# A change to a kernel

A Trainium2 kernel in Tile. Each change is traced through the code before it is run; then its result is given, and at the end why.

## The inputs

From the reference program:

~~~python
D_MODEL = 1024
BATCH = 1
SEQ = 1024
DEPTH = 2
HEAD_DIM = 64
A_HEADS = 4
A_QK_DIM = HEAD_DIM // 2
B_HEADS = 6
B_PATTERNS = ((128, 1), (512, 4), (2048, 16))
C_HEADS = 6
C_KV_HEADS = 2
C_HALF_WINDOW = 128
C_BLOCK = 128
Q_BLOCK = 128
N_ATTN_HEADS = A_HEADS + B_HEADS + C_HEADS
FFN_HIDDEN = -(-(8 * D_MODEL) // (3 * 256)) * 256
LN_EPS = 1e-5
NEG = -1e30
A_Q = A_HEADS * 2 * A_QK_DIM
A_K = A_HEADS * 2 * A_QK_DIM
A_V = A_HEADS * HEAD_DIM
B_Q = B_HEADS * HEAD_DIM
B_K = B_HEADS * HEAD_DIM
B_V = B_HEADS * HEAD_DIM
C_Q = C_HEADS * HEAD_DIM
C_K = C_KV_HEADS * HEAD_DIM
C_V = C_KV_HEADS * HEAD_DIM
IN_SPLITS = (A_Q, A_K, A_V, B_Q, B_K, B_V, C_Q, C_K, C_V)
IN_WIDTH = A_Q + A_K + A_V + B_Q + B_K + B_V + C_Q + C_K + C_V
VALUE_SLOTS = (2, 5, 8)
kernel_name = "hybrid_diff_dilated_swa_deepnorm_encoder"
_drawn_inputs = setup_inputs
def setup_inputs(seed: int = 0) -> dict:
    key = jax.random.key(seed)
    ks = jax.random.split(key, 13)
    beta = (8 * DEPTH) ** -0.25
    f32 = jnp.float32
    x = jax.random.normal(ks[0], (BATCH, SEQ, D_MODEL), f32)
    c = jax.random.normal(ks[1], (BATCH, D_MODEL), f32)
    w_ada = jax.random.normal(ks[2], (DEPTH, D_MODEL, 6 * D_MODEL), f32) * (0.1 * D_MODEL ** -0.5)
    b_ada = 0.02 * jax.random.normal(ks[3], (DEPTH, 6 * D_MODEL), f32)
    col_scale = np.ones((IN_WIDTH,), np.float32)
    off = 0
    for i, w in enumerate(IN_SPLITS):
        if i in VALUE_SLOTS:
            col_scale[off:off + w] = beta
        off += w
    w_in = jax.random.normal(ks[4], (DEPTH, D_MODEL, IN_WIDTH), f32) * (D_MODEL ** -0.5) * jnp.asarray(col_scale)
    lam = 0.1 * jax.random.normal(ks[5], (DEPTH, 4, A_QK_DIM), f32)
    subln_g = 1.0 + 0.02 * jax.random.normal(ks[6], (DEPTH, HEAD_DIM), f32)
    sink = 0.5 * jax.random.normal(ks[7], (DEPTH, C_HEADS), f32)
    w_out = jax.random.normal(ks[8], (DEPTH, D_MODEL, D_MODEL), f32) * (D_MODEL ** -0.5) * beta
    ln_g = 1.0 + 0.02 * jax.random.normal(ks[9], (DEPTH, 2, D_MODEL), f32)
    ln_b = 0.02 * jax.random.normal(ks[10], (DEPTH, 2, D_MODEL), f32)
    w_gu = jax.random.normal(ks[11], (DEPTH, D_MODEL, 2 * FFN_HIDDEN), f32) * (D_MODEL ** -0.5) * beta
    w_down = jax.random.normal(ks[12], (DEPTH, FFN_HIDDEN, D_MODEL), f32) * (FFN_HIDDEN ** -0.5) * beta
    return {"x": x, "c": c, "w_ada": w_ada, "b_ada": b_ada, "w_in": w_in, "lam": lam,
            "subln_g": subln_g, "sink": sink, "w_out": w_out, "ln_g": ln_g, "ln_b": ln_b,
            "w_gu": w_gu, "w_down": w_down}
def setup_inputs(seed=0):
    import zlib
    import numpy as np
    out = dict(_drawn_inputs(seed))
    spreads = {}
    factors = {'b_ada': 2.805, 'subln_g': 8.0, 'sink': 28.276}
    for name, (base, spread) in spreads.items():
        noise = np.random.default_rng([zlib.crc32(name.encode()), seed]).standard_normal(out[name].shape)
        drawn = base * np.exp(spread * noise) if base else spread * noise
        out[name] = __import__('jax').numpy.asarray(drawn.astype(out[name].dtype))
    for name, factor in factors.items():
        out[name] = (out[name] * factor).astype(out[name].dtype)
    return out
~~~

## The kernel

This version passes the check below. Parts that the changes do not touch are left out, as marked.

~~~python
import math
from contextlib import ExitStack
import numpy as np
import concourse.bass as bass
import concourse.tile as tile
from concourse import mybir
F32 = mybir.dt.float32
F32R = mybir.dt.float32r
F16 = mybir.dt.float16
BF16 = mybir.dt.bfloat16
I32 = mybir.dt.int32
AF = mybir.ActivationFunctionType
ALU = mybir.AluOpType
PSUM = bass.MemoryType.PSUM
DRAM = bass.MemoryType.DRAM
T = 1024
D = 1024
P = 128
NCH = 8
FH = 2816
NF = FH // P
DEPTH = 2
EPS = 1e-5
ALPHA = (2 * DEPTH) ** 0.25
BIG = 1e30
SLOPES = [float(np.float32(2.0 ** (-8.0 * i / 16))) for i in range(1, 17)]
SL_C = SLOPES[:6]
SL_A = SLOPES[6:10]
SL_B = SLOPES[10:]
C_ID, C_QS, C_BLK, C_D, C_DC = 0, 128, 136, 138, 138 + 1920
# ... lines 31 to 33 left out
C_ALL = C_I2 + 512
def const_table():
    p = np.arange(P)[:, None]
    t = np.zeros((P, C_ALL), np.float32)
    t[:, C_ID:C_ID + P] = np.eye(P)
# ... lines 39 to 41 left out
    for j in range(3):
        for r in range(2):
            t[64 * r:64 * r + 64, C_QS + 2 + j] = -(64 ** -0.5) / SL_B[2 * j + r]
            t[64 * r:64 * r + 64, C_QS + 5 + j] = -(64 ** -0.5) / SL_C[2 * j + r]
    t[:64, C_BLK] = 1.0 / 64
    t[64:, C_BLK + 1] = 1.0 / 64
    t[:, C_D:C_D + 1920] = np.abs(np.arange(1920)[None] - 896 - p)
    d = np.abs(p + 128 - np.arange(384)[None])
    t[:, C_DC:C_DC + 384] = np.where(d <= 128, d, BIG)
    d = np.abs(p + 64 - np.arange(256)[None])
    t[:, C_D1:C_D1 + 256] = np.where(d <= 64, d, BIG)
    for jt in range(2):
        d = np.abs(p + 128 * jt - np.arange(256)[None])
        n = (d <= 64).astype(int) + (d % 4 == 0)
        t[:, C_D23 + 256 * jt:C_D23 + 256 * jt + 256] = np.where(n > 0, 4.0 * d, BIG)
        t[:, C_I2 + 256 * jt:C_I2 + 256 * jt + 256] = n == 2
    return t
class Trunk:
    def __init__(self, ctx, tc, x, c, w_ada, b_ada, w_in, lam, subln_g, sink, w_out, ln_g, ln_b, w_gu, w_down, ct, out):
# ... lines 61 to 64 left out
        pool = lambda n, **k: ctx.enter_context(tc.tile_pool(name=n, bufs=1, **k))
        self.cp = pool("const")
        self.sb = pool("work")
        self.reg = None
        self.ps = pool("ps", space=PSUM)
        self.dr = pool("scratch", space=DRAM)
        self.n = 0
        self.pending = []
    BUFS = dict(H=16, O=16, X=8, E=3, raw=3, wh=2, wl=2, ST=4, BE=8, tab=1, V1=2, V2=2, bias=1, S=2, TA=2, MM=2)
    def t(self, tag, shape=(P, 1024), dt=F32):
        self.n += 1
        pool = self.ps if tag in ("S", "TA", "MM") else self.reg if tag in ("H", "BE", "tab", "V1", "V2", "bias") else self.sb
        return pool.tile(list(shape), dt, tag=tag, name=f"{tag}_{self.n}", bufs=self.BUFS[tag])
    def region(self):
        if self.reg is not None:
            self.reg.release()
        self.n += 1
        self.reg = self.tc.alloc_tile_pool(name=f"reg{self.n}", bufs=1, side="right", reuse_waits="tile")
    def small(self, shape, tag, bufs=2, dt=F32):
        self.n += 1
        return self.sb.tile(list(shape), dt, tag=tag, name=f"{tag}_{self.n}", bufs=bufs)
    def const(self, shape, name, dt=F32):
        return self.cp.tile(list(shape), dt, tag=name, name=name)
    def split(self, hi, lo, src):
        self.nc.scalar.copy(hi, src)
        self.nc.vector.tensor_tensor(out=lo, in0=src, in1=hi.bitcast(F32), op=ALU.subtract)
    def setup(self):
# ... lines 92 to 105 left out
        nc.sync.dma_start(crow, self.c.rearrange("o (k p) -> (o k) p", p=P))
        ps = self.t("MM", (P, 512))
        nc.tensor.transpose(ps[:, :NCH], crow, self.ident[:NCH, :NCH])
        self.csil = self.const([P, NCH], "csil")
        nc.scalar.activation(self.csil, ps[:, :NCH], AF.Silu)
        self.vec, self.der, self.lamneg, self.sinkb, self.subg = [], [], [], [], []
        for l in range(DEPTH):
            rows = self.t("E", (80, P))
            nc.sync.dma_start(rows[0:48], self.b_ada[l].rearrange("(j p) -> j p", p=P))
            nc.sync.dma_start(rows[48:64], self.ln_g[l].rearrange("i (k p) -> (i k) p", p=P))
            nc.sync.dma_start(rows[64:80], self.ln_b[l].rearrange("i (k p) -> (i k) p", p=P))
            ps = self.t("MM", (P, 512))
            nc.tensor.transpose(ps[:, :80], rows, self.ident[:80, :80])
            v = self.const([P, 80], f"vec{l}")
            nc.vector.tensor_copy(v, ps[:, :80])
            self.vec.append(v)
            self.der.append(self.const([P, 48], f"der{l}"))
            linit = 0.8 - 0.6 * math.exp(-0.3 * l)
            g0 = self.const([P, 1], f"subg{l}")
# ... lines 125 to 144 left out
            self.lamneg.append(ln)
    def mod_block(self, l, b, tag="ST"):
        nc = self.nc
        acc = self.t(tag, (P, 512))
        for k in range(NCH):
            raw = self.t(tag, (P, 512))
            nc.sync.dma_start(raw, self.w_ada[l, k * P:(k + 1) * P, b * 512:(b + 1) * 512])
            if k == 0:
                nc.vector.tensor_scalar(out=acc, in0=raw, scalar1=self.csil[:, 0:1], scalar2=None, op0=ALU.mult)
            else:
                nc.vector.scalar_tensor_tensor(out=acc, in0=raw, scalar=self.csil[:, k:k + 1], in1=acc, op0=ALU.mult, op1=ALU.add)
        self.pending.append((l, b, acc))
    def mod_finish(self):
        for a in self.pending:
            self.mod_columns(*a)
        self.pending = []
    def mod_columns(self, l, b, acc):
        nc = self.nc
        ps = self.t("MM", (P, 512))
# ... lines 164 to 173 left out
    def load_w(self, src, kt):
        nc = self.nc
        wh, wl = self.t("wh", dt=F32R), self.t("wl", dt=F32R)
        for k in range(0, kt, 4):
            n = min(4, kt - k)
            raw = self.t("raw", (P, 512))
            nc.sync.dma_start(raw[:, :n * P].rearrange("p (k m) -> p k m", m=P), src[k * P:(k + n) * P].rearrange("(k p) m -> p k m", p=P))
            with self.tc.high_priority():
                self.split(wh[:, k * P:(k + n) * P], wl[:, k * P:(k + n) * P], raw[:, :n * P])
        return [a[:, :kt * P].rearrange("p (k m) -> p k m", m=P) for a in (wh, wl)]
    def proj(self, ps, w, a, half):
        nc = self.nc
        wh, wl = w
        sl = slice(half * 512, half * 512 + 512)
        n = len(a)
        for k, (ah, al) in enumerate(a):
            nc.tensor.matmul(ps, wh[:, k], ah[:, sl], start=k == 0, stop=False)
            nc.tensor.matmul(ps, wh[:, k], al[:, sl], start=False, stop=False)
            nc.tensor.matmul(ps, wl[:, k], ah[:, sl], start=False, stop=k == n - 1)
    def rsqrt(self, v, w):
        nc = self.nc
        y = self.small([P, w], "rsy", 2)
        nc.vector.tensor_scalar(out=y.bitcast(I32), in0=v.bitcast(I32), scalar1=-0.5, scalar2=1597463007.0, op0=ALU.mult, op1=ALU.add)
        for _ in range(3):
            a = self.small([P, w], "rsa", 2)
            nc.vector.tensor_tensor(out=a, in0=y, in1=y, op=ALU.mult)
            nc.vector.scalar_tensor_tensor(out=a, in0=a, scalar=-0.5, in1=v, op0=ALU.mult, op1=ALU.mult)
            z = self.small([P, w], "rsy", 2)
            nc.vector.scalar_tensor_tensor(out=z, in0=a, scalar=1.5, in1=y, op0=ALU.add, op1=ALU.mult)
            y = z
        return y
    def modulate(self, X, H, l, b, half):
        nc = self.nc
        sl = slice(half * 512, half * 512 + 512)
        d = self.der[l]
        for k in range(NCH):
            h = self.t("ST", (P, 512))
            nc.gpsimd.tensor_scalar(out=h, in0=X[k][:, sl], scalar1=d[:, (b + 1) * 8 + k:(b + 1) * 8 + k + 1],
                                    scalar2=d[:, b * 8 + k:b * 8 + k + 1], op0=ALU.mult, op1=ALU.add)
            self.split(H[k][0][:, sl], H[k][1][:, sl], h)
    def add_sum(self, acc, X, d, half):
        sl = slice(half * 512, half * 512 + 512)
        if d == 1:
            acc.append(self.t("ST", (P, 512)))
            self.nc.gpsimd.tensor_tensor(out=acc[0], in0=X[0][:, sl], in1=X[1][:, sl], op=ALU.add)
        elif d > 1:
            self.nc.gpsimd.tensor_tensor(out=acc[0], in0=acc[0], in1=X[d][:, sl], op=ALU.add)
    def layer_norm(self, X, l, i, half, acc):
        nc = self.nc
        sl = slice(half * 512, half * 512 + 512)
        gv = self.vec[l][:, 48 + 8 * i:56 + 8 * i]
        bv = self.vec[l][:, 64 + 8 * i:72 + 8 * i]
        mean = self.t("S", (P, 512))
        nc.tensor.matmul(mean, self.mean1.to_broadcast([P, P]), acc[0], start=True, stop=True)
        sums = []
        for k in (0, 4, 1, 5, 2, 6, 3, 7):
            nc.vector.tensor_tensor(out=X[k][:, sl], in0=X[k][:, sl], in1=mean, op=ALU.subtract)
            sq = self.t("ST", (P, 512))
            nc.scalar.activation(sq, X[k][:, sl], AF.Square)
            if k % 4 == 0:
                sums.append(sq)
            else:
                g = k // 4
                (nc.vector if g else nc.gpsimd).tensor_tensor(out=sums[g], in0=sums[g], in1=sq, op=ALU.add)
        var = self.t("S", (P, 512))
        for b in range(4):
            for g in range(2):
                nc.tensor.matmul(var[:, b:b + 1], sums[g][:, b * P:(b + 1) * P], self.mean1[:, 0:1], start=g == 0, stop=g == 1)
        v = self.small([P, 4], "var")
        nc.vector.tensor_scalar(out=v, in0=var[:, :4], scalar1=EPS / ALPHA ** 2, scalar2=None, op0=ALU.add)
        r = self.rsqrt(v, 4)
        rb = self.t("S", (P, 512))
        for b in range(4):
            nc.tensor.matmul(rb[:, b * P:(b + 1) * P], r[:, b:b + 1].to_broadcast([P, P]), self.ident, start=True, stop=True)
        for k in range(NCH):
            xs = X[k][:, sl]
            nc.vector.scalar_tensor_tensor(out=xs, in0=xs, scalar=gv[:, k:k + 1], in1=rb, op0=ALU.mult, op1=ALU.mult)
            nc.scalar.activation(xs, xs, AF.Identity, bias=bv[:, k:k + 1])
    def group_a(self, l, H, outs):
# ... lines 253 to 261 left out
        keep = self.dr.tile([4, 2, P, T], F32, name=f"ka{self.n}", tag=f"ka{self.n}")
        VT = [[self.t("O", dt=F32R).rearrange("p (b h c) -> p b h c", b=4, h=2) for _ in range(2)] for _ in range(2)]
        for half in range(2):
# ... lines 265 to 292 left out
        for j in range(2):
            V = VT[j]
            stacks = []
            for m in range(4):
                Q, K = self.t("X", dt=F32R), self.t("X", dt=F32R)
# ... lines 298 to 303 left out
            for r in range(2):
                a = 2 * j + r
                m_a = SL_A[a]
                for g in range(4):
                    pt = [[self.t("O", dt=F32R).rearrange("p (k q) -> p k q", q=256) for _ in range(2)] for _ in range(2)]
                    for qi in range(2):
# ... lines 310 to 312 left out
                        for m in range(2):
                            Q, K = stacks[2 * r + m]
                            S = self.t("S")
# ... lines 316 to 349 left out
            for half in range(2):
# ... lines 351 to 367 left out
                self.split(oh[:, sl], ol[:, sl], raw[:, sl])
    def project_bc(self, l, H, kqk, kv):
        nc = self.nc
        for j in (9, 12, 13, 0, 3, 6, 10, 1, 4, 7, 11, 2, 5, 8):
            yield
            wt = self.load_w(self.w_in[l][:, 768 + j * P:768 + (j + 1) * P], NCH)
            q = self.qs[:, 2 + j:3 + j] if j < 3 else self.qs[:, j - 4:j - 3] if 9 <= j < 12 else None
            for half in range(2):
                sl = slice(half * 512, half * 512 + 512)
                ps = self.t("MM", (P, 512))
                self.proj(ps, wt, H, half)
                if 6 <= j < 9 or j == 13:
                    jv = 3 if j == 13 else j - 6
                    vt, vs = self.t("ST", (P, 512)), self.t("ST", (P, 512))
                    nc.scalar.copy(vt, ps)
                    ps = self.t("MM", (P, 512))
                    for b in range(4):
                        nc.tensor.transpose(ps[:, b * P:(b + 1) * P], vt[:, b * P:(b + 1) * P], self.ident)
                    nc.scalar.copy(vs, ps)
                    nc.sync.dma_start(kv[jv, sl].rearrange("(b p) f -> p b f", p=P), vs.rearrange("p (b f) -> p b f", f=P))
                    continue
                jq = j if j < 6 else j - 3
                hi, lo = self.t("ST", (P, 512), F32R), self.t("ST", (P, 512), F32R)
                if q is not None:
                    nc.scalar.mul(hi, ps, q)
                    nc.vector.scalar_tensor_tensor(out=lo, in0=ps, scalar=q, in1=hi.bitcast(F32), op0=ALU.mult, op1=ALU.subtract)
                else:
                    self.split(hi, lo, ps)
                nc.sync.dma_start(kqk[jq, 0, :, sl], hi.bitcast(F32))
                nc.sync.dma_start(kqk[jq, 1, :, sl], lo.bitcast(F32))
    def fetch(self, src, tag="X"):
        t = self.t(tag)
        self.nc.sync.dma_start(t, src)
        return t
    def stack_q(self, src, r, tag):
        out = []
        for u in range(2):
            t = self.t(tag, dt=F32R)
            self.nc.sync.dma_start(t.bitcast(F32), src[u, 64 * r:64 * r + 64].rearrange("(o p) t -> o p t", o=1).to_broadcast([2, 64, T]))
            out.append(t)
        return out
    def stack_k(self, src, r, tag):
        t = self.t(tag, dt=F32R)
        self.nc.sync.dma_start(t.bitcast(F32), src[:, 64 * r:64 * r + 64])
        return t
    def scores(self, out, Q, K):
        self.nc.tensor.matmul(out, Q[0], K, start=True, stop=False)
        self.nc.tensor.matmul(out, Q[1], K, start=False, stop=True)
    def transpose_pv(self, av, e, blocks, r, flip, opened=False, last=False):
        nc = self.nc
        ps = self.t("TA", (P, 512))
        pt = self.t("ST", (P, 512))
        for b, (v, c0, c1) in enumerate(blocks):
            nc.tensor.transpose(ps[:c1 - c0, b * P:b * P + P], e[:, c0:c1], self.ident)
        cp = nc.scalar.copy if flip else nc.vector.tensor_copy
        if all(c1 - c0 == P for _, c0, c1 in blocks):
            cp(pt[:, :len(blocks) * P], ps[:, :len(blocks) * P])
        else:
            for b, (v, c0, c1) in enumerate(blocks):
                cp(pt[:c1 - c0, b * P:b * P + P], ps[:c1 - c0, b * P:b * P + P])
        for b, (v, c0, c1) in enumerate(blocks):
            kk = slice(0, c1 - c0)
            nc.tensor.matmul(av, v[kk], pt[kk, b * P:b * P + P], start=b == 0 and not opened,
                             stop=b == len(blocks) - 1 and (last or not opened))
    def groups_bc(self, l, kqk, kv):
        nc = self.nc
        tab = self.t("tab", (P, 1664))
        nc.sync.dma_start(tab, self.ct[:, C_DC:C_DC + 1664])
        self.dc, self.d1, self.d23, self.i2 = tab[:, 0:384], tab[:, 384:640], tab[:, 640:1152], tab[:, 1152:1664]
        vc = self.fetch(kv[3].rearrange("(b p) f -> p b f", p=P)).rearrange("p (b f) -> p b f", f=P)
        kc, V = {}, {}
        O = [(self.t("O", dt=F32R), self.t("O", dt=F32R)) for _ in range(6)]
        S = {}
        for h in range(8):
            if h >= 2:
                self.b_values(l, h - 2, V[(h - 2) // 2], O[(h - 2) // 2], *S[h - 2])
            if h < 6:
                if h % 2 == 0:
                    V[h // 2] = self.b_load(kv[h // 2])
                S[h] = self.b_scores(l, h, kqk)
                if l == 0:
                    self.mod_finish()
                    self.mod_block(0, 4 + h, "raw")
                    if h == 5:
                        self.mod_finish()
                        self.mod_block(0, 10, "raw")
            if 1 <= h < 7:
                self.c_head(l, h - 1, kqk, kc, vc, O[3 + (h - 1) // 2])
        if l == 0:
            self.mod_finish()
            self.mod_block(0, 11, "raw")
            self.mod_finish()
        return O
    def c_head(self, l, h, kqk, kc, vc, O):
        nc = self.nc
        j, r, kv, m_h = h // 2, h % 2, h // 3, SL_C[h]
        fr = slice(64 * r, 64 * r + 64)
        if kv not in kc:
            kc[kv] = self.stack_k(kqk[9], kv, "X")
        Q = self.stack_q(kqk[6 + j], r, "E")
        mn, ls = self.small([P, 8], "Cmn"), self.small([P, 8], "Cls")
        sk, rc = self.small([P, 8], "Csk"), self.small([P, 8], "Crc")
        nsk = self.small([P, 1], "Cns")
        nc.vector.tensor_scalar(out=nsk, in0=self.sinkb[l][:, h:h + 1], scalar1=-1.0, scalar2=None, op0=ALU.mult)
        for half in range(2):
            av = self.t("MM", (P, 512))
            es = []
            for i2 in (2 * half, 2 * half + 1):
                S = self.t("S").rearrange("p (u k) -> p u k", u=2)
                e = self.t(("wh", "wl")[i2 % 2], (P, 2, 384))
                es.append(e)
                for u in range(2):
                    i = i2 * 2 + u
                    k0, k1 = max(0, i - 1) * P, min(8, i + 2) * P
                    c0 = k0 - (i - 1) * P
                    cs = slice(c0, c0 + k1 - k0)
                    self.scores(S[:, u, cs], [q[:, i * P:(i + 1) * P] for q in Q], kc[kv][:, k0:k1])
                    nc.vector.tensor_tensor_reduce(out=e[:, u, cs], in0=S[:, u, cs], in1=self.dc[:, cs], op0=ALU.add, op1=ALU.min,
                                                   scale=m_h, scalar=nsk, accum_out=mn[:, i:i + 1])
                    nc.scalar.activation(e[:, u, cs], e[:, u, cs], AF.Exp, bias=mn[:, i:i + 1], scale=-1.0, accum_out=ls[:, i:i + 1])
            ii = slice(4 * half, 4 * half + 4)
            nc.scalar.activation(sk[:, ii], mn[:, ii], AF.Exp, bias=self.sinkb[l][:, h:h + 1])
            nc.vector.tensor_tensor(out=sk[:, ii], in0=sk[:, ii], in1=ls[:, ii], op=ALU.add)
            nc.vector.reciprocal(rc[:, ii], sk[:, ii])
            for i in range(4 * half, 4 * half + 4):
                e = es[i // 2 - 2 * half][:, i % 2]
                bl = [b for b in range(3) if 0 <= i - 1 + b < 8]
                cs = slice(bl[0] * P, bl[-1] * P + P)
                nc.gpsimd.tensor_scalar(out=e[:, cs], in0=e[:, cs], scalar1=rc[:, i:i + 1], scalar2=1.0, op0=ALU.mult, op1=ALU.mult)
                self.transpose_pv(av[fr, (i % 4) * P:(i % 4 + 1) * P], e,
                                  [(vc[:, i - 1 + b, 64 * kv:64 * kv + 64], b * P, b * P + P) for b in bl], r, i % 2)
            sl = slice(half * 512, half * 512 + 512)
            self.split(O[0][fr, sl], O[1][fr, sl], av[fr])
    def b_load(self, kv):
        nc = self.nc
        V1 = self.t("V1", (P, 9, P))
        nc.sync.dma_start(V1[0:64, 0], kv[0:64])
        nc.sync.dma_start(V1[:, 1:8], kv[64:960].rearrange("(b p) f -> p b f", p=P))
        nc.sync.dma_start(V1[0:64, 8], kv[960:1024])
        V2 = self.t("V2", (P, 2, 4, P))
        for jt in range(2):
            nc.sync.dma_start(V2[:, jt], kv[512 * jt:512 * jt + 512].rearrange("(p c) f -> p c f", c=4))
        return V1, V2
    def b_scores(self, l, h, kqk):
        nc = self.nc
        j, r, m_h = h // 2, h % 2, SL_B[h]
        own = self.small([P, 2, 8, 2], "Bst", 3)
        Q = self.stack_q(kqk[j], r, "X")
        K = self.stack_k(kqk[3 + j], r, "X")
        qc = [q.rearrange("f (j p c) -> f c j p", j=2, c=4) for q in Q]
        kcl = K.rearrange("f (j c) -> f c j", c=4)
        bias = self.t("bias", (P, 512))
        nc.vector.scalar_tensor_tensor(out=bias, in0=self.i2, scalar=-math.log(2.0) / m_h, in1=self.d23, op0=ALU.mult, op1=ALU.add)
        E1, E2 = [], []
        for g in range(2):
            S = self.t("S").rearrange("p (u k) -> p u k", u=4)
            e = self.t("BE").rearrange("p (u k) -> p u k", u=4)
            E1.append(e)
            for u in range(4):
                i = 4 * g + u
                k0, k1 = max(0, i * P - 64), min(T, i * P + 192)
                cs = slice(k0 - i * P + 64, k1 - i * P + 64)
                self.scores(S[:, u, cs], [q[:, i * P:(i + 1) * P] for q in Q], K[:, k0:k1])
                nc.vector.tensor_tensor_reduce(out=e[:, u, cs], in0=S[:, u, cs], in1=self.d1[:, cs], op0=ALU.add, op1=ALU.min,
                                               scale=m_h, scalar=BIG, accum_out=own[:, 0, i, 0:1])
                nc.scalar.activation(e[:, u, cs], e[:, u, cs], AF.Exp, bias=own[:, 0, i, 0:1], scale=-1.0, accum_out=own[:, 0, i, 1:2])
        for jt in range(2):
            S = self.t("S").rearrange("p (u k) -> p u k", u=4)
            e = self.t("BE").rearrange("p (u k) -> p u k", u=4)
            E2.append(e)
            for c in range(4):
                u = 4 * jt + c
                self.scores(S[:, c], [q[:, c, jt] for q in qc], kcl[:, c])
                nc.vector.tensor_tensor_reduce(out=e[:, c], in0=S[:, c], in1=bias[:, jt * 256:jt * 256 + 256], op0=ALU.add, op1=ALU.min,
                                               scale=m_h, scalar=BIG, accum_out=own[:, 1, u, 0:1])
                nc.scalar.activation(e[:, c], e[:, c], AF.Exp, bias=own[:, 1, u, 0:1], scale=-1.0, accum_out=own[:, 1, u, 1:2])
        oth = self.small([P, 2, 8, 2], "Bso", 3)
        ex = self.dr.tile([2, T, 2], F32, name=f"bx{l}{h}", tag=f"bx{l}{h}")
        nat = lambda s: ex[s].rearrange("(i p) s -> p i s", p=P)
        cls = lambda s, jt: ex[s, 512 * jt:512 * jt + 512].rearrange("(p c) s -> p c s", c=4)
        nc.sync.dma_start(nat(0), own[:, 0])
        for jt in range(2):
            nc.sync.dma_start(cls(1, jt), own[:, 1, 4 * jt:4 * jt + 4])
        nc.sync.dma_start(oth[:, 0], nat(1))
        for jt in range(2):
            nc.sync.dma_start(oth[:, 1, 4 * jt:4 * jt + 4], cls(0, jt))
        return E1, E2, own, oth
    def b_values(self, l, h, V, O, E1, E2, own, oth):
        nc = self.nc
        V1, V2 = V
        r = h % 2
        fr = slice(64 * r, 64 * r + 64)
        a, b = own, oth
        M = self.small([P, 2, 8], "BM", 1)
        nc.vector.tensor_tensor(out=M, in0=a[:, :, :, 0], in1=b[:, :, :, 0], op=ALU.min)
        w = self.small([P, 2, 2, 8], "Bw", 1)
        nc.vector.tensor_tensor(out=w[:, 0], in0=M, in1=a[:, :, :, 0], op=ALU.subtract)
        nc.vector.tensor_tensor(out=w[:, 1], in0=M, in1=b[:, :, :, 0], op=ALU.subtract)
        nc.scalar.activation(w, w, AF.Exp)
        t1, t2 = self.small([P, 2, 8], "Bt1", 1), self.small([P, 2, 8], "Bt2", 1)
        nc.vector.tensor_tensor(out=t1, in0=w[:, 0], in1=a[:, :, :, 1], op=ALU.mult)
        nc.vector.tensor_tensor(out=t2, in0=w[:, 1], in1=b[:, :, :, 1], op=ALU.mult)
        nc.vector.tensor_tensor(out=t1, in0=t1, in1=t2, op=ALU.add)
        nc.vector.reciprocal(t2, t1)
        fac = self.small([P, 2, 8], "Bf")
        nc.vector.tensor_tensor(out=fac, in0=t2, in1=w[:, 0], op=ALU.mult)
        for half in range(2):
            sl = slice(half * 512, half * 512 + 512)
            av = self.t("MM", (P, 512))
            nc.tensor.matmul(av[fr], self.zero, self.zero[:, 0:1].to_broadcast([1, 512]), start=True, stop=False)
            cls = av[fr].rearrange("f (p c) -> f c p", c=4)
            for lay in (0, 1):
                for q in range(4):
                    i = 4 * half + q
                    e = (E2 if lay else E1)[half][:, q]
                    c0, c1 = (0, 256) if lay else (64 if i == 0 else 0, 192 if i == 7 else 256)
                    nc.gpsimd.tensor_scalar(out=e[:, c0:c1], in0=e[:, c0:c1], scalar1=fac[:, lay, i:i + 1], scalar2=1.0, op0=ALU.mult, op1=ALU.mult)
                    vs = [V2[:, 0, q, fr], V2[:, 1, q, fr]] if lay else [V1[:, i, fr], V1[:, i + 1, fr]]
                    self.transpose_pv(cls[:, q] if lay else av[fr, q * P:(q + 1) * P], e, [(vs[0], c0, 128), (vs[1], 128, c1)], r, q % 2, True, lay == 1 and q == 3)
            self.split(O[0][fr, sl], O[1][fr, sl], av[fr])
    def residual(self, X, l, b, d, half, ps):
        sl = slice(half * 512, half * 512 + 512)
        self.nc.vector.scalar_tensor_tensor(out=X[d][:, sl], in0=ps, scalar=self.der[l][:, b * 8 + d:b * 8 + d + 1], in1=X[d][:, sl], op0=ALU.mult, op1=ALU.add)
    def new_h(self):
        return [(self.t("H", dt=F32R), self.t("H", dt=F32R)) for _ in range(NCH)]
    def gate(self, l, f, H, halves, sg, hid):
        nc = self.nc
        wg = self.load_w(self.w_gu[l][:, f * P:(f + 1) * P], NCH)
        for half in halves:
            ps = self.t("MM", (P, 512))
            self.proj(ps, wg, H, half)
            nc.scalar.activation(sg[:, half * 512:half * 512 + 512], ps, AF.Silu)
        wu = self.load_w(self.w_gu[l][:, FH + f * P:FH + (f + 1) * P], NCH)
        for half in halves:
            sl = slice(half * 512, half * 512 + 512)
            ps = self.t("TA", (P, 512))
            self.proj(ps, wu, H, half)
            nc.vector.tensor_tensor(out=sg[:, sl], in0=ps, in1=sg[:, sl], op=ALU.mult)
            self.split(hid[0][:, sl], hid[1][:, sl], sg[:, sl])
    def down(self, l, fs, hid, X, halves, acc=None):
        for d in range(NCH):
            wd = self.load_w(self.w_down[l][fs[0] * P:(fs[-1] + 1) * P, d * P:(d + 1) * P], len(fs))
            for half in halves:
                S = self.t("S", (P, 512))
                self.proj(S, wd, hid, half)
                self.residual(X, l, 5, d, half, S)
                if acc is not None:
                    self.add_sum(acc, X, d, half)
    GROUPS = ((0, 4), (4, 8), (8, 11), (11, 14), (14, 18), (18, 22))
    def ffn(self, l, X, H, norm):
        groups = [list(range(a, b)) for a, b in self.GROUPS]
        new = lambda: (self.t("O", dt=F32R), self.t("O", dt=F32R))
        for n, fs in enumerate(groups):
            last = n == len(groups) - 1
            hid = [new() for _ in fs]
            if n == 0 or last:
                for half in range(2):
                    for f, h in zip(fs, hid):
                        self.gate(l, f, H, (half,), self.t("E"), h)
                    if last:
                        if half:
                            norm[1]()
                        acc = []
                        self.down(l, fs, hid, X, (half,), acc)
                        norm[0](half, acc)
                if not last:
                    self.down(l, fs, hid, X, (0, 1))
            else:
                for f, h in zip(fs, hid):
                    self.gate(l, f, H, (0, 1), self.t("E"), h)
                self.mod_finish()
                self.down(l, fs, hid, X, (0, 1))
            if l + 1 < DEPTH and n < 4:
                for b in range(3 * n, min(12, 3 * n + 3)):
                    self.mod_block(l + 1, b)
    def output(self, X, half):
        nc = self.nc
        for i in range(4 * half, 4 * half + 4):
            o = self.t("O")
            for kh in range(2):
                ps = self.t("TA", (P, 512))
                for b in range(4):
                    k = kh * 4 + b
                    nc.tensor.transpose(ps[:, b * P:(b + 1) * P], X[k][:, i * P:(i + 1) * P], self.ident)
                (nc.scalar.copy if kh else nc.vector.tensor_copy)(o[:, kh * 512:kh * 512 + 512], ps)
            nc.sync.dma_start(self.out[0, i * P:(i + 1) * P, :], o)
    def run(self):
        nc = self.nc
        self.setup()
        X = [self.t("X") for _ in range(NCH)]
        for i in range(NCH):
            st = self.t("O")
            nc.sync.dma_start(st, self.x[0, i * P:(i + 1) * P, :])
            for kh in range(2):
                ps = self.t("TA", (P, 512))
                for b in range(4):
                    k = kh * 4 + b
                    nc.tensor.transpose(ps[:, b * P:(b + 1) * P], st[:, k * P:(k + 1) * P], self.ident)
                for b in range(4):
                    k = kh * 4 + b
                    (nc.scalar.copy if b % 2 else nc.vector.tensor_copy)(X[k][:, i * P:(i + 1) * P], ps[:, b * P:(b + 1) * P])
        for b in (2, 3, 0, 1):
            self.mod_block(0, b)
            self.mod_finish()
        self.region()
        H = self.new_h()
        for half in range(2):
            self.modulate(X, H, 0, 0, half)
        for l in range(DEPTH):
            xk = self.dr.tile([NCH, P, T], F32, name=f"xk{l}", tag=f"xk{l}")
            for k in range(NCH):
                nc.sync.dma_start(xk[k], X[k])
            O = []
            kqk = self.dr.tile([10, 2, P, T], F32, name=f"kqk{l}", tag=f"kqk{l}")
            kv = self.dr.tile([4, T, P], F32, name=f"kv{l}", tag=f"kv{l}")
            ga, gb = self.group_a(l, H, O), self.project_bc(l, H, kqk, kv)
            for u, _ in enumerate(ga):
                if u % 7 in (0, 2, 4):
                    next(gb, None)
            for _ in gb:
                pass
            self.region()
            O += self.groups_bc(l, kqk, kv)
            X = [self.fetch(xk[k], "X") for k in range(NCH)]
            self.region()
            H = self.new_h()
            for half in range(2):
                acc = []
                for d in range(NCH):
                    wt = self.load_w(self.w_out[l][:, d * P:(d + 1) * P], NCH)
                    ps = self.t("MM", (P, 512))
                    self.proj(ps, wt, O, half)
                    self.residual(X, l, 2, d, half, ps)
                    self.add_sum(acc, X, d, half)
                self.layer_norm(X, l, 0, half, acc)
                self.modulate(X, H, l, 3, half)
            last = l + 1 == DEPTH
            nxt = []
            def norm_half(half, acc):
                self.layer_norm(X, l, 1, half, acc)
                if last:
                    self.output(X, half)
                elif half:
                    self.modulate(X, nxt, l + 1, 0, half)
            def switch():
                if not last:
                    self.region()
                    nxt.extend(self.new_h())
                    self.modulate(X, nxt, l + 1, 0, 0)
            self.ffn(l, X, H, (norm_half, switch))
            H = nxt
        self.reg.release()
def trunk(tc, *args):
    with ExitStack() as ctx:
        Trunk(ctx, tc, *args).run()
_INS = ["x", "c", "w_ada", "b_ada", "w_in", "lam", "subln_g", "sink", "w_out", "ln_g", "ln_b", "w_gu", "w_down"]
def kernel(**inputs):
    import concourse.bacc as _bacc
    from concourse.bass_utils import run_bass_kernel_spmd as _run
    nc = _bacc.Bacc("TRN2", target_bir_lowering=False, num_devices=1)
    arrays, args = {}, []
    for name in _INS:
        a = np.ascontiguousarray(inputs[name])
        arrays[f"in_{name}"] = a
        args.append(nc.dram_tensor(f"in_{name}", a.shape, mybir.dt.from_np(a.dtype), kind="ExternalInput").ap())
    ct = const_table()
    arrays["in_ct"] = ct
    args.append(nc.dram_tensor("in_ct", ct.shape, F32, kind="ExternalInput").ap())
    args.append(nc.dram_tensor("out_0", (1, T, D), F32, kind="ExternalOutput").ap())
    with tile.TileContext(nc) as tc:
        trunk(tc, *args)
    r = _run(nc, [arrays], core_ids=[0])
    return r.results[0]["out_0"]
~~~

## The check

Each version is built for the chip and then run in the instruction-level simulator with its race detector on. The run must end, and the outputs must be finite and agree with the reference within bounds. A version can fail by a data race, a semaphore race, a deadlock, NaN or inf, wrong values, a read of memory that it has not written, or a refusal by the build. The simulator fills memory that was never written with NaN and refuses most reads of bytes that still belong to an earlier tile. Tile gives a tile its slot at its first write; tiles of one tag take their slots in the order in which the code first writes them, while other ready work may be reordered; a deadlock over slots is found when the kernel is built.

## Change 1, to the kernel above

~~~diff
--- before.py
+++ after.py
@@ -65,21 +65,29 @@
         pool = lambda n, **k: ctx.enter_context(tc.tile_pool(name=n, bufs=1, **k))
         self.cp = pool("const")
         self.sb = pool("work")
-        self.reg = None
+        self.reg = self.psr = None
         self.ps = pool("ps", space=PSUM)
         self.dr = pool("scratch", space=DRAM)
         self.n = 0
         self.pending = []
-    BUFS = dict(H=16, O=16, X=8, E=3, raw=3, wh=2, wl=2, ST=4, BE=8, tab=1, V1=2, V2=2, bias=1, S=2, TA=2, MM=2)
+    BUFS = dict(H=16, O=16, X=8, E=3, raw=3, wh=2, wl=2, ST=4, BE=8, tab=1, V1=2, V2=2, bias=1, TA=2, MM=2)
     def t(self, tag, shape=(P, 1024), dt=F32):
         self.n += 1
-        pool = self.ps if tag in ("S", "TA", "MM") else self.reg if tag in ("H", "BE", "tab", "V1", "V2", "bias") else self.sb
+        if tag in ("S", "AV"):
+            return self.psr.tile(list(shape), dt, tag=tag, name=f"{tag}_{self.n}", bufs=self.banks[tag])
+        pool = self.ps if tag in ("TA", "MM") else self.reg if tag in ("H", "BE", "tab", "V1", "V2", "bias") else self.sb
         return pool.tile(list(shape), dt, tag=tag, name=f"{tag}_{self.n}", bufs=self.BUFS[tag])
     def region(self):
         if self.reg is not None:
             self.reg.release()
         self.n += 1
         self.reg = self.tc.alloc_tile_pool(name=f"reg{self.n}", bufs=1, side="right", reuse_waits="tile")
+    def psum(self, **banks):
+        if self.psr is not None:
+            self.psr.release()
+        self.n += 1
+        self.banks = banks
+        self.psr = self.tc.alloc_tile_pool(name=f"psr{self.n}", bufs=1, space=PSUM, reuse_waits="tile")
     def small(self, shape, tag, bufs=2, dt=F32):
         self.n += 1
         return self.sb.tile(list(shape), dt, tag=tag, name=f"{tag}_{self.n}", bufs=bufs)
@@ -435,69 +443,97 @@
         nc.sync.dma_start(tab, self.ct[:, C_DC:C_DC + 1664])
         self.dc, self.d1, self.d23, self.i2 = tab[:, 0:384], tab[:, 384:640], tab[:, 640:1152], tab[:, 1152:1664]
         vc = self.fetch(kv[3].rearrange("(b p) f -> p b f", p=P)).rearrange("p (b f) -> p b f", f=P)
-        kc, V = {}, {}
-        O = [(self.t("O", dt=F32R), self.t("O", dt=F32R)) for _ in range(6)]
-        S = {}
-        for h in range(8):
-            if h >= 2:
-                self.b_values(l, h - 2, V[(h - 2) // 2], O[(h - 2) // 2], *S[h - 2])
-            if h < 6:
+        kc, V, O, st = {}, {}, {}, {}
+        def pair(j):
+            if j not in O:
+                O[j] = (self.t("O", dt=F32R), self.t("O", dt=F32R))
+            return O[j]
+        def scores():
+            for h in range(6):
                 if h % 2 == 0:
                     V[h // 2] = self.b_load(kv[h // 2])
-                S[h] = self.b_scores(l, h, kqk)
-                if l == 0:
-                    self.mod_finish()
-                    self.mod_block(0, 4 + h, "raw")
-                    if h == 5:
-                        self.mod_finish()
-                        self.mod_block(0, 10, "raw")
-            if 1 <= h < 7:
-                self.c_head(l, h - 1, kqk, kc, vc, O[3 + (h - 1) // 2])
-        if l == 0:
-            self.mod_finish()
-            self.mod_block(0, 11, "raw")
-            self.mod_finish()
-        return O
-    def c_head(self, l, h, kqk, kc, vc, O):
-        nc = self.nc
-        j, r, kv, m_h = h // 2, h % 2, h // 3, SL_C[h]
-        fr = slice(64 * r, 64 * r + 64)
+                yield from self.b_scores(l, h, kqk, st)
+        def values():
+            for h in range(6):
+                yield from self.b_values(l, h, V[h // 2], pair(h // 2), *st.pop(h))
+        def chead():
+            prev = None
+            for h in range(6):
+                for half in range(2):
+                    if half == 0:
+                        c = self.c_setup(l, h, kqk, kc)
+                    cur = self.c_values(l, h, c, half, vc, pair(3 + h // 2))
+                    for i in range(4 * half, 4 * half + 4):
+                        self.c_scores(h, c, i, kc)
+                        if prev is not None:
+                            next(prev)
+                        yield
+                    prev = cur
+            for _ in prev:
+                yield
+        bs, bv, ch = scores(), values(), chead()
+        live = True
+        n = 0
+        while live:
+            live = False
+            for start, g in ((self.LAG, bv), (0, bs), (self.CLAG, ch)):
+                if n < start:
+                    live = True
+                elif next(g, self) is not self:
+                    live = True
+            if l == 0 and n in (8, 16, 24):
+                self.mod_finish()
+                if n < 24:
+                    self.mod_block(0, 3 + n // 8, "raw")
+            n += 1
+        return [O[j] for j in range(6)]
+    LAG, CLAG = 12, 4
+    def c_setup(self, l, h, kqk, kc):
+        nc = self.nc
+        j, r, kv = h // 2, h % 2, h // 3
         if kv not in kc:
             kc[kv] = self.stack_k(kqk[9], kv, "X")
         Q = self.stack_q(kqk[6 + j], r, "E")
-        mn, ls = self.small([P, 8], "Cmn"), self.small([P, 8], "Cls")
-        sk, rc = self.small([P, 8], "Csk"), self.small([P, 8], "Crc")
         nsk = self.small([P, 1], "Cns")
         nc.vector.tensor_scalar(out=nsk, in0=self.sinkb[l][:, h:h + 1], scalar1=-1.0, scalar2=None, op0=ALU.mult)
-        for half in range(2):
-            av = self.t("MM", (P, 512))
-            es = []
-            for i2 in (2 * half, 2 * half + 1):
-                S = self.t("S").rearrange("p (u k) -> p u k", u=2)
-                e = self.t(("wh", "wl")[i2 % 2], (P, 2, 384))
-                es.append(e)
-                for u in range(2):
-                    i = i2 * 2 + u
-                    k0, k1 = max(0, i - 1) * P, min(8, i + 2) * P
-                    c0 = k0 - (i - 1) * P
-                    cs = slice(c0, c0 + k1 - k0)
-                    self.scores(S[:, u, cs], [q[:, i * P:(i + 1) * P] for q in Q], kc[kv][:, k0:k1])
-                    nc.vector.tensor_tensor_reduce(out=e[:, u, cs], in0=S[:, u, cs], in1=self.dc[:, cs], op0=ALU.add, op1=ALU.min,
-                                                   scale=m_h, scalar=nsk, accum_out=mn[:, i:i + 1])
-                    nc.scalar.activation(e[:, u, cs], e[:, u, cs], AF.Exp, bias=mn[:, i:i + 1], scale=-1.0, accum_out=ls[:, i:i + 1])
-            ii = slice(4 * half, 4 * half + 4)
-            nc.scalar.activation(sk[:, ii], mn[:, ii], AF.Exp, bias=self.sinkb[l][:, h:h + 1])
-            nc.vector.tensor_tensor(out=sk[:, ii], in0=sk[:, ii], in1=ls[:, ii], op=ALU.add)
-            nc.vector.reciprocal(rc[:, ii], sk[:, ii])
-            for i in range(4 * half, 4 * half + 4):
-                e = es[i // 2 - 2 * half][:, i % 2]
-                bl = [b for b in range(3) if 0 <= i - 1 + b < 8]
-                cs = slice(bl[0] * P, bl[-1] * P + P)
-                nc.gpsimd.tensor_scalar(out=e[:, cs], in0=e[:, cs], scalar1=rc[:, i:i + 1], scalar2=1.0, op0=ALU.mult, op1=ALU.mult)
-                self.transpose_pv(av[fr, (i % 4) * P:(i % 4 + 1) * P], e,
-                                  [(vc[:, i - 1 + b, 64 * kv:64 * kv + 64], b * P, b * P + P) for b in bl], r, i % 2)
-            sl = slice(half * 512, half * 512 + 512)
-            self.split(O[0][fr, sl], O[1][fr, sl], av[fr])
+        return dict(Q=Q, nsk=nsk, mn=self.small([P, 8], "Cmn"), ls=self.small([P, 8], "Cls"), e={})
+    def c_scores(self, h, c, i, kc):
+        nc = self.nc
+        u = i % 2
+        if u == 0:
+            c["t"] = self.t(("wh", "wl")[i // 2 % 2], (P, 2, 384))
+        e = c["e"][i] = c["t"][:, u]
+        S = self.t("S", (P, 512))
+        k0, k1 = max(0, i - 1) * P, min(8, i + 2) * P
+        c0 = k0 - (i - 1) * P
+        cs = slice(c0, c0 + k1 - k0)
+        mn, ls = c["mn"], c["ls"]
+        self.scores(S[:, cs], [q[:, i * P:(i + 1) * P] for q in c["Q"]], kc[h // 3][:, k0:k1])
+        nc.vector.tensor_tensor_reduce(out=e[:, cs], in0=S[:, cs], in1=self.dc[:, cs], op0=ALU.add, op1=ALU.min,
+                                       scale=SL_C[h], scalar=c["nsk"], accum_out=mn[:, i:i + 1])
+        nc.scalar.activation(e[:, cs], e[:, cs], AF.Exp, bias=mn[:, i:i + 1], scale=-1.0, accum_out=ls[:, i:i + 1])
+    def c_values(self, l, h, c, half, vc, O):
+        nc = self.nc
+        r, kv = h % 2, h // 3
+        fr = slice(64 * r, 64 * r + 64)
+        mn, ls = c["mn"], c["ls"]
+        sk, rc = self.small([P, 4], "Csk"), self.small([P, 4], "Crc")
+        ii = slice(4 * half, 4 * half + 4)
+        nc.scalar.activation(sk, mn[:, ii], AF.Exp, bias=self.sinkb[l][:, h:h + 1])
+        nc.vector.tensor_tensor(out=sk, in0=sk, in1=ls[:, ii], op=ALU.add)
+        nc.vector.reciprocal(rc, sk)
+        av = self.t("AV", (P, 512))
+        for n, i in enumerate(range(4 * half, 4 * half + 4)):
+            e = c["e"].pop(i)
+            bl = [b for b in range(3) if 0 <= i - 1 + b < 8]
+            cs = slice(bl[0] * P, bl[-1] * P + P)
+            nc.gpsimd.tensor_scalar(out=e[:, cs], in0=e[:, cs], scalar1=rc[:, n:n + 1], scalar2=1.0, op0=ALU.mult, op1=ALU.mult)
+            self.transpose_pv(av[fr, n * P:(n + 1) * P], e,
+                              [(vc[:, i - 1 + b, 64 * kv:64 * kv + 64], b * P, b * P + P) for b in bl], r, i % 2)
+            if n == 3:
+                sl = slice(half * 512, half * 512 + 512)
+                self.split(O[0][fr, sl], O[1][fr, sl], av[fr])
+            yield
     def b_load(self, kv):
         nc = self.nc
         V1 = self.t("V1", (P, 9, P))
@@ -508,7 +544,7 @@
         for jt in range(2):
             nc.sync.dma_start(V2[:, jt], kv[512 * jt:512 * jt + 512].rearrange("(p c) f -> p c f", c=4))
         return V1, V2
-    def b_scores(self, l, h, kqk):
+    def b_scores(self, l, h, kqk, st):
         nc = self.nc
         j, r, m_h = h // 2, h % 2, SL_B[h]
         own = self.small([P, 2, 8, 2], "Bst", 3)
@@ -518,29 +554,29 @@
         kcl = K.rearrange("f (j c) -> f c j", c=4)
         bias = self.t("bias", (P, 512))
         nc.vector.scalar_tensor_tensor(out=bias, in0=self.i2, scalar=-math.log(2.0) / m_h, in1=self.d23, op0=ALU.mult, op1=ALU.add)
-        E1, E2 = [], []
-        for g in range(2):
-            S = self.t("S").rearrange("p (u k) -> p u k", u=4)
-            e = self.t("BE").rearrange("p (u k) -> p u k", u=4)
-            E1.append(e)
-            for u in range(4):
-                i = 4 * g + u
-                k0, k1 = max(0, i * P - 64), min(T, i * P + 192)
-                cs = slice(k0 - i * P + 64, k1 - i * P + 64)
-                self.scores(S[:, u, cs], [q[:, i * P:(i + 1) * P] for q in Q], K[:, k0:k1])
-                nc.vector.tensor_tensor_reduce(out=e[:, u, cs], in0=S[:, u, cs], in1=self.d1[:, cs], op0=ALU.add, op1=ALU.min,
-                                               scale=m_h, scalar=BIG, accum_out=own[:, 0, i, 0:1])
-                nc.scalar.activation(e[:, u, cs], e[:, u, cs], AF.Exp, bias=own[:, 0, i, 0:1], scale=-1.0, accum_out=own[:, 0, i, 1:2])
-        for jt in range(2):
-            S = self.t("S").rearrange("p (u k) -> p u k", u=4)
-            e = self.t("BE").rearrange("p (u k) -> p u k", u=4)
-            E2.append(e)
-            for c in range(4):
-                u = 4 * jt + c
-                self.scores(S[:, c], [q[:, c, jt] for q in qc], kcl[:, c])
-                nc.vector.tensor_tensor_reduce(out=e[:, c], in0=S[:, c], in1=bias[:, jt * 256:jt * 256 + 256], op0=ALU.add, op1=ALU.min,
-                                               scale=m_h, scalar=BIG, accum_out=own[:, 1, u, 0:1])
-                nc.scalar.activation(e[:, c], e[:, c], AF.Exp, bias=own[:, 1, u, 0:1], scale=-1.0, accum_out=own[:, 1, u, 1:2])
+        E = [[None, None], [None, None]]
+        for half in range(2):
+            for lay in range(2):
+                e = E[lay][half] = self.t("BE").rearrange("p (u k) -> p u k", u=4)
+                for q2 in range(2):
+                    S = self.t("S", (P, 512)).rearrange("p (u k) -> p u k", u=2)
+                    for u in range(2):
+                        q = 2 * q2 + u
+                        i = 4 * half + q
+                        if lay == 0:
+                            k0, k1 = max(0, i * P - 64), min(T, i * P + 192)
+                            cs = slice(k0 - i * P + 64, k1 - i * P + 64)
+                            self.scores(S[:, u, cs], [t[:, i * P:(i + 1) * P] for t in Q], K[:, k0:k1])
+                            bb = self.d1[:, cs]
+                        else:
+                            cs = slice(0, 256)
+                            self.scores(S[:, u], [t[:, q, half] for t in qc], kcl[:, q])
+                            bb = bias[:, half * 256:half * 256 + 256]
+                        nc.vector.tensor_tensor_reduce(out=e[:, q, cs], in0=S[:, u, cs], in1=bb, op0=ALU.add, op1=ALU.min,
+                                                       scale=m_h, scalar=BIG, accum_out=own[:, lay, i, 0:1])
+                        nc.scalar.activation(e[:, q, cs], e[:, q, cs], AF.Exp, bias=own[:, lay, i, 0:1], scale=-1.0, accum_out=own[:, lay, i, 1:2])
+                    if half + lay + q2 < 3:
+                        yield
         oth = self.small([P, 2, 8, 2], "Bso", 3)
         ex = self.dr.tile([2, T, 2], F32, name=f"bx{l}{h}", tag=f"bx{l}{h}")
         nat = lambda s: ex[s].rearrange("(i p) s -> p i s", p=P)
@@ -551,8 +587,9 @@
         nc.sync.dma_start(oth[:, 0], nat(1))
         for jt in range(2):
             nc.sync.dma_start(oth[:, 1, 4 * jt:4 * jt + 4], cls(0, jt))
-        return E1, E2, own, oth
-    def b_values(self, l, h, V, O, E1, E2, own, oth):
+        st[h] = (E, own, oth)
+        yield
+    def b_values(self, l, h, V, O, E, own, oth):
         nc = self.nc
         V1, V2 = V
         r = h % 2
@@ -576,15 +613,19 @@
             av = self.t("MM", (P, 512))
             nc.tensor.matmul(av[fr], self.zero, self.zero[:, 0:1].to_broadcast([1, 512]), start=True, stop=False)
             cls = av[fr].rearrange("f (p c) -> f c p", c=4)
-            for lay in (0, 1):
+            for lay in range(2):
                 for q in range(4):
                     i = 4 * half + q
-                    e = (E2 if lay else E1)[half][:, q]
+                    e = E[lay][half][:, q]
                     c0, c1 = (0, 256) if lay else (64 if i == 0 else 0, 192 if i == 7 else 256)
                     nc.gpsimd.tensor_scalar(out=e[:, c0:c1], in0=e[:, c0:c1], scalar1=fac[:, lay, i:i + 1], scalar2=1.0, op0=ALU.mult, op1=ALU.mult)
                     vs = [V2[:, 0, q, fr], V2[:, 1, q, fr]] if lay else [V1[:, i, fr], V1[:, i + 1, fr]]
-                    self.transpose_pv(cls[:, q] if lay else av[fr, q * P:(q + 1) * P], e, [(vs[0], c0, 128), (vs[1], 128, c1)], r, q % 2, True, lay == 1 and q == 3)
-            self.split(O[0][fr, sl], O[1][fr, sl], av[fr])
+                    end = lay == 1 and q == 3
+                    self.transpose_pv(cls[:, q] if lay else av[fr, q * P:(q + 1) * P], e, [(vs[0], c0, 128), (vs[1], 128, c1)], r, q % 2, True, end)
+                    if end:
+                        self.split(O[0][fr, sl], O[1][fr, sl], av[fr])
+                    if q % 2:
+                        yield
     def residual(self, X, l, b, d, half, ps):
         sl = slice(half * 512, half * 512 + 512)
         self.nc.vector.scalar_tensor_tensor(out=X[d][:, sl], in0=ps, scalar=self.der[l][:, b * 8 + d:b * 8 + d + 1], in1=X[d][:, sl], op0=ALU.mult, op1=ALU.add)
@@ -624,6 +665,9 @@
                 for half in range(2):
                     for f, h in zip(fs, hid):
                         self.gate(l, f, H, (half,), self.t("E"), h)
+                    if l == 0 and n == 0:
+                        self.mod_block(0, 10 + half, "raw")
+                        self.mod_finish()
                     if last:
                         if half:
                             norm[1]()
@@ -680,6 +724,7 @@
             O = []
             kqk = self.dr.tile([10, 2, P, T], F32, name=f"kqk{l}", tag=f"kqk{l}")
             kv = self.dr.tile([4, T, P], F32, name=f"kv{l}", tag=f"kv{l}")
+            self.psum(S=2)
             ga, gb = self.group_a(l, H, O), self.project_bc(l, H, kqk, kv)
             for u, _ in enumerate(ga):
                 if u % 7 in (0, 2, 4):
@@ -687,7 +732,9 @@
             for _ in gb:
                 pass
             self.region()
+            self.psum(S=3, AV=1)
             O += self.groups_bc(l, kqk, kv)
+            self.psum(S=4)
             X = [self.fetch(xk[k], "X") for k in range(NCH)]
             self.region()
             H = self.new_h()
@@ -695,10 +742,15 @@
                 acc = []
                 for d in range(NCH):
                     wt = self.load_w(self.w_out[l][:, d * P:(d + 1) * P], NCH)
+                    if l == 0 and half == 0 and d % 2 == 0:
+                        self.mod_finish()
+                        self.mod_block(0, 6 + d // 2, "raw")
                     ps = self.t("MM", (P, 512))
                     self.proj(ps, wt, O, half)
                     self.residual(X, l, 2, d, half, ps)
                     self.add_sum(acc, X, d, half)
+                if l == 0 and half == 0:
+                    self.mod_finish()
                 self.layer_norm(X, l, 0, half, acc)
                 self.modulate(X, H, l, 3, half)
             last = l + 1 == DEPTH
@@ -717,6 +769,7 @@
             self.ffn(l, X, H, (norm_half, switch))
             H = nxt
         self.reg.release()
+        self.psr.release()
 def trunk(tc, *args):
     with ExitStack() as ctx:
         Trunk(ctx, tc, *args).run()
~~~

### Trace

1. Hunks in diff order.
   - `__init__`, `BUFS`, `t`: `S` leaves pool `ps`. `S` and new `AV` come from `self.psr` with `bufs=self.banks[tag]`.
   - `psum()`: releases and reallocates a PSUM pool.
   - `groups_bc`: three generators (`bv`, `bs`, `ch`) stepped by counter `n`, `LAG`=12, `CLAG`=4. It emits mod blocks 4 and 5 only.
   - `c_head` becomes `c_setup`, `c_scores`, `c_values`: tags E, X, wh, wl, S, AV, Cmn, Cls, Csk, Crc, Cns, and TA and ST through `transpose_pv`.
   - `b_scores`: half/lay/q2 order, one-bank `S`, yields, result into `st[h]`.
   - `b_values`: yields, `E[lay][half]`.
   - `ffn`: blocks 10 and 11 on tag raw. `run`: blocks 6 to 9 on raw, three `psum` calls, final release.

2. PSUM space. `ps` holds TA=2 and MM=2 of (P,512), which is 4 banks. `psum(S=2)` serves `S = self.t("S")` in `group_a`, default (P,1024) F32: 4 KiB, 2 banks each, 4 banks. `psum(S=3, AV=1)` serves only (P,512) tiles: 4 banks. `psum(S=4)` serves `mean`, `var`, `rb` and `down`, all (P,512): 4 banks. Every phase totals 8, the bank count the Trainium skill's PSUM page gives.

3. Is `S` requested while `psr` is None? The printed lines of `setup` use MM. The X transposes use TA, `mod_columns` uses MM, and `modulate` uses no PSUM. `self.psum(S=2)` precedes the first step of `ga`, since generators start at `next`. Parts of `setup` are left out. `AV` is asked for only in `c_values`, between `psum(S=3, AV=1)` and `psum(S=4)`.

4. Does the release order of the pools nest? `psr` is allocated after `ps` in PSUM and released before the next allocation, and finally before the ExitStack closes `ps`. `reg` is SBUF, side right, so the two do not interleave in one space. TA and MM have both been used before the first `psum`, so `ps` gains no printed tag after it. `reuse_waits="tile"` is the argument `region` already uses, under which Tile still orders new tiles behind old ones on the same bytes.

5. Generator protocol. `next(g, self) is not self` is false only on exhaustion, as the yields give None. `b_scores` runs 8 (half, lay, q2) trips; `half + lay + q2 < 3` yields after 7, then `st[h] = ...; yield` makes 8. So `st[h]` exists at n = 8h+7. `b_values` yields at q=1,3 over lay and half: 8 per head. It starts at n = 12+8h: head 0 at 12 against 7, head 3 at 36 against 31, head 5 at 52 against 47. `st.pop(h)` always finds its key, and `V[h // 2]` was set at n=0, 16, 32.

6. `chead`: `cur` is only created at the start of a half; its body first runs at `next(prev)` in the following half. Head 0: ch steps 0..3 score i=0..3, and steps 4..7 score i=4..7 with values of i=0..3. Four `next(prev)` calls meet four yields, so no StopIteration escapes. The `split` at `n == 3` precedes the fourth yield. The last half is drained by `for _ in prev`. `c`, `h`, `half` and `O` are bound as arguments, so head 0 half 1 still uses head 0's dictionary during head 1. `c["e"].pop(i)` for i=4..7 finds entries set at steps 4..7.

7. Are the BE slots enough? Allocation k (order half, lay) falls at n=2k; its last read is at n=13+2k. Allocation k+8 falls at 2k+16, later than 2k+13. Eight suffice. V1/V2: j=0 is last read at n=27 and the third load is at n=32, so two suffice. `Bst` of head h is last read at 12+8h and the third successor comes at 8h+24. `Bso` is first written at 8h+7 and also has three.

8. X has 8 slots. `vc` takes 1, head 0 takes 3 at n=0, `kc[0]` takes 1 at n=4, head 1 takes 3 at n=8: exactly 8. At n=16 head 0's three have been read for the last time by n=7. `kc[1]` comes at ch step 24, n=28, when `kc[0]` was last read at n=27. The 8 fetches after `groups_bc` follow every read.

9. wh/wl: `c["t"]` alternates wh (i=0), wl (2), wh (4), wl (6). The third wh is at step 8; the first is last read for i=1 at step 5. Third wl at step 10, first last read at step 7. E: 2 tiles per head out of 3, and the next `c_setup` follows all of the head's `c_scores`. Cmn/Cls last into the first 4 steps of the next head: two live, two slots. Csk/Crc turn over once per half.

10. O: `group_a` leaves 2 pairs and `pair` creates 6: 16 tiles, the bound. Slots come at first write, after `group_a`'s temporaries are done. The list `[O[j] for j in range(6)]` keeps B pairs first, then C pairs, as before.

11. Accumulation bits. For C, each i starts with `start=True` in AV; the Trainium skill's PSUM page says that clears bits over the whole bank in the written quadrants. Earlier columns are already complete and keep data. Could another head's group be open there? AV has one user, and `c_values` instances run strictly one after another. For B, `av` is an MM tile opened by the zero matmul and held across four yields. The other MM user, `mod_columns`, gets the other slot, hence another bank. At n=16 the prior half's `av` was split at n=15, so at most one MM is held there.

12. S contents in `b_scores`: u=0 is finished before u=1 starts in the same bank; the reads cover only `cs`. Indices: old `q[:, c, jt]`, `kcl[:, c]`, `own[:, 1, 4*jt+c]` equal new `t[:, q, half]`, `kcl[:, q]`, `own[:, 1, 4*half+q]`. The bias slice follows `half`. In `b_values`, `E[lay][half][:, q]` matches. Edge blocks i=0 and i=7 keep 64.. and ..192 on both sides. `c_scores` uses at most 384 of 512 columns. `rc[:, n:n + 1]` matches the [P,4] tile, filled from `mn[:, ii]` and `ls[:, ii]`.

13. Are modulation columns ready in time? Blocks 4 and 5 are emitted at n=8 and 16, finished at 16 and 24: chunk 2, read by `residual(X, l, 2, ...)` afterwards. Blocks 6..9 at d=0,2,4,6 with the last finish before `layer_norm`: chunks 3 and 4, read by `modulate(X, H, l, 3, half)` after it. Blocks 10 and 11 are finished within the half loop of ffn n=0, before `self.down(l, fs, hid, X, (0, 1))`: chunk 5. The sequence 2,3,0,1,4..11 is unchanged. The body of `mod_columns` is partly left out.

14. Does raw=3 deadlock in the output projection? First writes run raw0, acc, raw1, raw2...; acc stays until `mod_finish` two d later. `load_w` at d=1 and d=2 streams through the two other slots, each freed by its split. `mod_finish` precedes the next `mod_block`, so never two accs. In ffn the finish is immediate; the next weight loads come after.

15. Removed code: the old second `mod_block` cluster at h==5 and the closing finish are replaced as in step 13. No explicit waits existed; Tile derives them. Operand engines are unchanged: gpsimd never touches PSUM.

16. Weighing: no printed line shows a lost value, a slot cycle or an overfull memory. The riskiest new access is the reuse of banks by successive `psr` pools with different tile sizes, closed by the waits that Tile still adds under `reuse_waits="tile"`; the 4-bank totals show that the pools fit. Next is the BE reuse across the lag, closed by 2k+16 > 2k+13. What remains is left-out lines using `S` early and builder behaviour for the PSUM pool. The forecast is a pass.

Verdict before the run: it passes the check (chance of passing: 82 in 100).

### Result

The version passed the check.

## Why change 1 passed

A near version deadlocked:

~~~text
DeadlockException: Deadlock detected!
Tile Cns_3329_16305 (needed by I-16306, InstTensorScalarPtr from kernel.py::498) is waiting for a slot of tag 'Cns' of pool 'work' (bufs=2); all of that tag's slots are held by Cns_3171_15681, Cns_3231_15909.
Tile raw_1473_6367 (needed by I-6370, InstTensorScalarPtr from kernel.py::161) is waiting for a slot of tag 'raw' of pool 'work' (bufs=3); all of that tag's slots are held by raw_1434_6169, raw_1454_6268, raw_1474_6368.
If the tiles on a line above must be live at the same time, raise bufs= for their tag or give some of them another tag.
  line 789, in kernel: with tile.TileContext(nc) as tc:
~~~

From that version to this one:

~~~diff
--- before.py
+++ after.py
@@ -744,11 +744,12 @@
                     wt = self.load_w(self.w_out[l][:, d * P:(d + 1) * P], NCH)
                     if l == 0 and half == 0 and d % 2 == 0:
+                        self.mod_finish()
                         self.mod_block(0, 6 + d // 2, "raw")
-                        if d == 6:
-                            self.mod_finish()
                     ps = self.t("MM", (P, 512))
                     self.proj(ps, wt, O, half)
                     self.residual(X, l, 2, d, half, ps)
                     self.add_sum(acc, X, d, half)
+                if l == 0 and half == 0:
+                    self.mod_finish()
                 self.layer_norm(X, l, 0, half, acc)
                 self.modulate(X, H, l, 3, half)
~~~

The easiest place to break is `self.mod_block(0, 6 + d // 2, "raw")` in the output projection. It shares the three `raw` slots with `load_w`. Each block keeps `acc` live until `mod_columns` reads it, and to start it needs one slot for `acc` and one for its first `raw`.

The near version finished only after the d=6 block. By count, `raw_1434` and `raw_1454` are the accumulators of d=0 and d=2: five tiles per d, one `ST` tile at d=1 and nine tiles per block give the gap of 20. `raw_1473` is the d=4 accumulator, 19 further on, and `raw_1474` its first input. Two old accumulators plus that input fill three slots. The input is released only after the write of `acc`, and that write has no slot. The finish cannot come earlier, because its `MM` tiles are first written after that of the d=5 projection, whose weight loads queue for `raw` behind `raw_1473`.

`self.mod_finish()` before each block, and once after the loop, leaves one accumulator live, so two slots stay free. The `Cns` line is likely a later consequence; it does not fix the cause. The deciding rule is the stated slot rule: tiles of one tag are first written in code order, and the message lists the holders.

On a chip. No chip run of this version is shown, and a pass in the simulator leaves that open.

The trace in hindsight. The forecast was right. Step 14 decided it: `mod_finish` precedes each block, "so never two accs", and the near version's message shows what two cost.

Step 9 is false in "Cmn/Cls last into the first 4 steps of the next head": `mn` and `ls` are read before the first yield of `c_values`, so one step. Step 11 is false in "held across four yields": the split precedes the fourth yield, so three. Neither alters a finding.

Step 9 omits `Cns`, the other tag in the message. Steps 3, 10 and 13 lean on left-out lines, and step 4 on what `reuse_waits="tile"` does. The pass settles these doubts for the simulator only.

To carry over. When accumulators that wait for a later finish share a slot tag with streamed loads, count at each new block the accumulators still pending plus the block's own input and accumulator against `bufs`, and check that the finish comes before the block that would exceed it.
